# A change to a kernel

A Trainium2 kernel in raw Bass. Each change is traced through the code before it is run; then its result is given, and at the end why.

## The inputs

From the reference program:

~~~python
D_MODEL = 1024
BATCH = 1
SEQ = 512
DEPTH = 2
DEC_BATCH = 8
DEC_SEQ = 8
PAST_LEN = 2048
PAGE_SIZE = 128
D_MIX = D_MODEL
RET_HEADS = 4
RET_DK = D_MIX // 2 // RET_HEADS
RET_DV = RET_DK
RET_WIDTH = RET_HEADS * RET_DV
RET_CHUNK = 128
MLA_HEADS = 4
MLA_NOPE = 128
MLA_ROPE = 64
MLA_DV = (D_MIX - RET_WIDTH) // MLA_HEADS
MLA_WIDTH = MLA_HEADS * MLA_DV
Q_RANK = 384
KV_RANK = 256
MLA_SCALE = (MLA_NOPE + MLA_ROPE) ** -0.5
ATTN_BLOCK = 128
ROPE_BASE = 10000.0
EPS = 1e-6
GN_EPS = 1e-5
NEG_INF = -1e30
IN_COLS = 2 * RET_HEADS * RET_DK + 2 * RET_WIDTH + Q_RANK + KV_RANK + MLA_ROPE + MLA_WIDTH
kernel_name = "hymba_retention_mla_decode_step"
_drawn_inputs = setup_inputs
def setup_inputs(seed: int = 0) -> dict:
    key = jax.random.key(seed)
    ks = jax.random.split(key, 24)
    f32 = jnp.float32
    n_pages = PAST_LEN // PAGE_SIZE
    n_used = DEC_BATCH * n_pages
    n_pool = n_used + n_used // 4
    def nrm(k, shape, scale):
        return jax.random.normal(k, shape, f32) * scale
    def gain(k, n):
        return 1.0 + 0.02 * jax.random.normal(k, (DEPTH, n), f32)
    page_table = jax.random.permutation(ks[0], n_pool)[:n_used].reshape(DEC_BATCH, n_pages).astype(jnp.int32)
    return {
        "x_prompt": nrm(ks[1], (BATCH, SEQ, D_MODEL), 1.0),
        "x_sample": nrm(ks[2], (DEC_BATCH, DEC_SEQ, D_MODEL), 1.0),
        "cache_ckv": nrm(ks[3], (DEPTH, n_pool, PAGE_SIZE, KV_RANK), 1.0),
        "cache_kpe": nrm(ks[4], (DEPTH, n_pool, PAGE_SIZE, MLA_ROPE), 1.0),
        "state_ret": nrm(ks[5], (DEPTH, DEC_BATCH, RET_HEADS, RET_DK, RET_DV), 0.5),
        "page_table": page_table,
        "norm_w": gain(ks[6], D_MODEL),
        "w_in": nrm(ks[7], (DEPTH, D_MODEL, IN_COLS), D_MODEL ** -0.5),
        "q_a_norm_w": gain(ks[8], Q_RANK),
        "w_qb": nrm(ks[9], (DEPTH, Q_RANK, MLA_HEADS * (MLA_NOPE + MLA_ROPE)), Q_RANK ** -0.5),
        "qn_w": gain(ks[10], MLA_NOPE),
        "qp_w": gain(ks[11], MLA_ROPE),
        "kv_a_norm_w": gain(ks[12], KV_RANK),
        "kp_w": gain(ks[13], MLA_ROPE),
        "w_kb": nrm(ks[14], (DEPTH, KV_RANK, MLA_HEADS * MLA_NOPE), KV_RANK ** -0.5),
        "kn_w": gain(ks[15], MLA_NOPE),
        "w_vb": nrm(ks[16], (DEPTH, KV_RANK, MLA_HEADS * MLA_DV), KV_RANK ** -0.5),
        "ret_gn_w": gain(ks[17], RET_WIDTH),
        "w_out": nrm(ks[18], (DEPTH, D_MIX, D_MODEL), D_MIX ** -0.5),
    }
def setup_inputs(seed=0):
    import zlib
    import numpy as np
    out = dict(_drawn_inputs(seed))
    spreads = {}
    factors = {'cache_ckv': 2.788,
     'cache_kpe': 5.388,
     'q_a_norm_w': 8.0,
     'qn_w': 8.0,
     'qp_w': 8.0,
     'kv_a_norm_w': 2.865,
     'kp_w': 2.754,
     'kn_w': 8.0,
     'ret_gn_w': 4.887}
    for name, (base, spread) in spreads.items():
        noise = np.random.default_rng([zlib.crc32(name.encode()), seed]).standard_normal(out[name].shape)
        drawn = base * np.exp(spread * noise) if base else spread * noise
        out[name] = __import__('jax').numpy.asarray(drawn.astype(out[name].dtype))
    for name, factor in factors.items():
        out[name] = (out[name] * factor).astype(out[name].dtype)
    return out
~~~

## The kernel

This version passes the check below. Parts that the changes do not touch are left out, as marked.

~~~python
import numpy as np
import concourse.bass as bass
from concourse import mybir
from concourse.alu_op_type import AluOpType as ALU
FP32 = mybir.dt.float32
FP32R = mybir.dt.float32r
INT32 = mybir.dt.int32
ACT = mybir.ActivationFunctionType
AX = mybir.AxisListType
P = 128
DEPTH, D, SEQ = 2, 1024, 512
NB, NT = 8, 8
PAGE, NPAGE, POOL = 128, 16, 160
H, DK = 4, 128
ROPE, QR, KVR = 64, 384, 256
TILES = SEQ // P + 1
S_TILE = TILES - 1
ST = NB * NT
TOK = SEQ + ST
DC = D // P
KC = KVR // P
QC = QR // P
HW = H * DK
C_K, C_V, C_GR, C_QL = HW, 2 * HW, 3 * HW, 4 * HW
C_C = C_QL + QR
C_KPE = C_C + KVR
C_GA = C_KPE + ROPE
H0 = 2 * D
COLS = C_GA + HW
NG = 8
GW = COLS // NG
OG = (0, 344, 684, 1024)
SCALE = float((DK + ROPE) ** -0.5)
EPS, GN_EPS, NEG = 1e-6, 1e-5, -1e30
PAIRS = NPAGE // 2
HALF = NPAGE // 2
# ... lines 37 to 39 left out
HQ = H * NT
GROUPS = P // HQ
LOG_G = np.log1p(-np.exp2(-5.0 - np.arange(H, dtype=np.float32))).astype(np.float32)
def rows(t):
    return ST if t == S_TILE else P
def constants():
# ... lines 46 to 54 left out
    place = np.stack([p, p % NT], 1).astype(np.float64) + 1.0
# ... lines 56 to 72 left out
    parts = [("ident", np.eye(P)), ("neg_half", np.full((P, 1), -0.5)), ("fold", fold), ("pick", pick), ("ones", np.ones((P, P))), ("causal", causal), ("future", future),
             ("step_mask", step_mask), ("new_mask", new_mask), ("own", own), ("cos_r", cr), ("sin_r", sr),
             ("cos_a", ca), ("sin_a", sa), ("decay", decay), ("chunk_decay", chunk_decay),
             ("key_mean", np.tile([[1.0 / DK, EPS]], (P, 1)))]
# ... lines 77 to 84 left out
def build(nc, x_prompt, x_sample, cache_ckv, cache_kpe, state_ret, page_table, norm_w, w_in, q_a_norm_w,
          w_qb, qn_w, qp_w, kv_a_norm_w, kp_w, w_kb, kn_w, w_vb, ret_gn_w, w_out, const,
          y_prompt, y_sample, ckv_p, kpe_p, ret_p, ckv_s, kpe_s, ret_s):
    base = [(nc.sbuf_base + 63) // 64 * 64]
    def place(name, shape, dt=FP32, at=base):
        n = 4 * int(np.prod(shape[1:]))
        tensor = nc.alloc_sbuf_tensor_at(name, shape, dt, offset=at[0])
        at[0] += (n + 31) // 32 * 32
        return tensor
    z = place("z", [P, TILES, COLS])
    cst = place("cst", [P, CONST.shape[1]])
    def const_view(name):
        a, n = PLACE[name]
        return cst[:, a:a + n]
    ident, ones, neg_half = const_view("ident"), const_view("ones"), const_view("neg_half")
# ... lines 100 to 106 stand in the diff
    qp_b = place("qp_b", [P, ROPE])
    kp_b = place("kp_b", [P, ROPE])
    qk_w = place("qk_w", [P, 2])
    qkn_w = place("qkn_w", [P, 1])
    wqb = place("wqb", [P, QC, H * (DK + ROPE)])
    wkb = place("wkb", [P, KC, HW])
    SMALL_END = base[0]
    wq_hi = place("wq_hi", [P, KC, HQ + HW + HQ], FP32R)
    wq_lo = place("wq_lo", [P, KC, HQ + HW + HQ], FP32R)
    wvb = place("wvb", [P, KC, HW])
# ... lines 117 to 122 stand in the diff
    S0_AT = END - 4 * H * NB * DK
    KP_AT = S0_AT - 4 * NPAGE * ROPE
    HT_AT = END - 2 * 4 * DC * SEQ
    at = [HT_AT]
    hT_lo = place("hT_lo", [P, DC, SEQ], FP32R, at)
    hT_hi = place("hT_hi", [P, DC, SEQ], FP32R, at)
    at = [A0]
    hT_s = place("hT_s", [P, DC, 2 * ST], FP32R, at)
    RAW_AT = at[0]
    raw = place("raw", [P, 4, 2, GW], FP32, at)
    W0_AT = at[0]
    w_hi, w_lo = [], []
    for par in range(2):
        w_hi.append(place(f"w_hi{par}", [P, DC, GW], FP32R, at))
        w_lo.append(place(f"w_lo{par}", [P, DC, GW], FP32R, at))
    W1_AT = W0_AT + 2 * 4 * DC * GW
# ... lines 139 to 141 left out
    at = [NORM_AT]
    w0_hi = place("w0_hi", [P, DC, N0], FP32R, at)
    w0_lo = place("w0_lo", [P, DC, N0], FP32R, at)
# ... lines 145 to 183 left out
    S = place("S", [P, H, DK], FP32, at)
# ... lines 185 to 231 left out
    ps = nc.alloc_psum_tensor("ps", [P, 8, 512], FP32)
    layer_sems = []
    def sem(name, per_layer=True):
        s = nc.alloc_semaphore(name)
        if per_layer:
            layer_sems.append(s)
        return s
    NBLK = H * S_TILE
    TURN_AFTER = (-1, 1, 4, 8, 11)
    BANK = (1, 2, 3, 4, 6)
    X_BANKS = (0, 5, 7)
    Y_BANKS = (0, 5)
    OUT_ORDER = [(0, 0), (0, 1), (0, 2), (0, 3), (1, 0), (0, S_TILE), (1, 1), (1, 2), (1, 3), (1, S_TILE)] \
        + [(2, t) for t in range(TILES)]
    NTH = {gt: i + 1 for i, gt in enumerate(OUT_ORDER)}
    N_OUT = len(OUT_ORDER)
    LAST_TILES = (0, 1, 2, S_TILE, 3)
    def nth(g, t, L):
        if g == 2 and L + 1 == DEPTH:
            return N_OUT - TILES + 1 + LAST_TILES.index(t)
        return NTH[g, t]
# ... lines 253 to 256 left out
    W_PAR = (None, 1, 0)
    W0_AT_PAIR = (0, 2, 3)
    def mix_tile(k):
        return S_TILE if k == 0 else k - 1
    engines = ("tensor", "scalar", "vector", "gpsimd")
# ... lines 262 to 269 stand in the diff
    cleared = sem("cleared", False)
    x_sq, x_rs, x_normed, x_turned, x_hi, x_lo = (sem(n) for n in
        ("x_squared", "x_inv_root", "x_normed", "x_turned", "x_hi_kept", "x_lo_kept"))
    w_hi_ok, w_lo_ok, z_in_psum, z_kept = (sem(n) for n in
        ("w_hi_ready", "w_lo_ready", "z_in_psum", "z_kept"))
    pads_ok = sem("pads_zero")
    lat_sq, lat_rs, lat_ok, gr_tanh, gr_ok, gate_tanh, gate_ok = (sem(n) for n in
        ("latents_squared", "latents_inv_root", "latents_ready", "ret_gates_tanh", "ret_gates_ready",
         "gates_tanh", "gates_ready"))
    lat_turned, lat_kept, q_ps, q_sq, q_ss, qn_rs, qp_rs, qp_scaled, qp_ok, q_ok, q_turned, qp_turned, q_kept, qp_kept = (sem(n) for n in
        ("latents_turned", "latents_kept", "q_in_psum", "q_squared", "q_summed", "qn_inv_root", "qp_inv_root",
         "qp_scaled", "qp_ready", "qn_ready", "qn_turned", "qp_turned", "qn_kept", "qp_kept"))
    v_ps, k_ps, k_sq, k_ss, k_rs, k_ok, k_turned, k_kept, v_kept = (sem(n) for n in
        ("v_in_psum", "k_in_psum", "k_squared", "k_summed", "k_inv_root", "k_normed", "k_turned", "k_kept", "v_kept"))
    wkbT_ps, wkbT_kept, absorb_ps, absorb_kept, snew_ps, wkb_hi_ok, qkn_ok = (sem(n) for n in
        ("wkbT_in_psum", "wkbT_kept", "absorbed_in_psum", "absorbed_kept", "new_scores_in_psum",
         "wkb_hi_ready", "qkn_ready"))
    rope2, rope_mix, roped, r_turned, r_kept, a_ps, a_ok, o_ps, kvs_ps, s_ok, r_mean, r_rs, r_norm, y_ret = (
        sem(n) for n in
# ... lines 289 to 291 left out
    qs_ps, qs_kept, vm_ok, up_ps, up_ok, up_scaled = (sem(n) for n in
        ("step_read_in_psum", "step_read_kept", "step_v_masked", "step_update_in_psum",
         "step_state_added", "step_state_scaled"))
    sc_ps, sc_max, p_ok, pT_ps, pT_kept, po_ps, po_ok = (sem(n) for n in
        ("attn_scores_in_psum", "attn_max_ready", "attn_probs_ready", "attn_probs_turned",
         "attn_probs_kept", "attn_out_in_psum", "attn_y_ready"))
    c_turned, c_hi_ok, c_lo_ok, kp_turned, kpT_ok, kk_ps, kk_sq, kk_kept, kk_ss, kk_rs = (sem(n) for n in
        ("page_latents_turned", "page_hi_kept", "page_lo_kept", "page_kpe_turned", "page_kpe_kept",
         "page_keys_in_psum", "page_keys_squared", "page_scores_kept", "page_keys_summed", "page_inv_root"))
    qs_ok, rp_ps, rp_kept, ds_ok, m1_ok, m1_turned, m2_ok, mb_ps, sh_ok, pr_ok = (sem(n) for n in
        ("sequence_queries_beside_w", "rotary_scores_in_psum", "rotary_scores_kept", "half_scores_ready",
         "max_over_tiles", "max_turned", "max_diagonal", "max_spread", "scores_shifted", "probs_ready"))
    den_ok, den_ps, pv_ps, pv_all, on_ok, ot_ps, pv_ok = (sem(n) for n in
        ("denominators_summed", "denominators_turned", "latents_attended_a_quarter", "latents_attended", "latents_divided",
         "attended_turned", "attended_kept"))
    dy_ps = sem("decode_v_in_psum")
# ... lines 308 to 314 stand in the diff
                    y_ready, y_turned, y_hi, y_lo, out_ps, x_new, out_s_moved] + raw_in + page_in
    OUTS = 8
    X_OUTS = 6
    SMALL = 10
    block_cm = nc.Block()
    block = block_cm.__enter__()
    def zc(t, c0, n):
        return z[0:rows(t), t, c0:c0 + n]
    @block.sync
    def _(sp):
        yp_t = y_prompt[0].rearrange("(t p) d -> p t d", p=P)
        ys_t = y_sample.rearrange("b t d -> (b t) d")
        w_in_t = w_in.rearrange("l (c p) n -> l p c n", p=P)
        w_out_t = w_out.rearrange("l (c p) n -> l p c n", p=P)
# ... lines 329 to 336 stand in the diff
        def load_small(l):
            spread(gn_b[:, :], ret_gn_w, l, HW, wsmall_in)
            spread(qa_b[:, :], q_a_norm_w, l, QR, wsmall_in)
            spread(kva_b[:, :], kv_a_norm_w, l, KVR, wsmall_in)
            spread(qp_b[:, :], qp_w, l, ROPE, wsmall_in)
            spread(kp_b[:, :], kp_w, l, ROPE, wsmall_in)
            for n, w in enumerate((qn_w, kn_w)):
                row = w[l:l + 1, :] if isinstance(l, int) else w[bass.ds(l, 1), :]
                sp.dma_start(qk_w[:, n:n + 1], row.rearrange("l (p o) -> (l p) o", o=1)).then_inc(wsmall_in, 16)
            for dst, w in ((wqb, w_qb), (wkb, w_kb), (wvb, w_vb)):
                sp.dma_start(dst[:, :, :], w.rearrange("l (c p) n -> l p c n", p=P)[l]).then_inc(wsmall_in, 16)
        def load_x(t):
            src = x_sample.rearrange("b t d -> (b t) d") if t == S_TILE else x_prompt[0, t * P:(t + 1) * P, :]
            sp.dma_start(zc(t, 0, D), src).then_inc(x_in[t], 16)
# ... lines 351 to 357 stand in the diff
        sp.dma_start(cst[:, FIRST:], const[:, FIRST:]).then_inc(const_in, 16)
        sp.dma_start(pages[:, :], page_table.rearrange("b n -> (b n)").rearrange("(o n) -> o n", o=1))\
            .then_inc(pages_in, 16)
        load_small(0)
        sp.wait_ge(pages_in, 16)
        for L in range(DEPTH):
            for g in range(1, NG):
                for k in range(4):
                    sp.wait_ge(w_lo_ok, N_W * L + g * 4 + (k - 3))
                    sp.dma_start(raw[:, k, :, :], w_in_t[L][:, 2 * k:2 * k + 2, g * GW:(g + 1) * GW])\
                        .then_inc(raw_in[k], 16)
            sp.wait_ge(z_in_psum, NG * TILES)
            for h in range(H):
                sp.dma_start(S0[:, h, :, :], state_ret[L:L + 1, :, h, :, :]
                             .rearrange("l b k e -> k (l b) e")).then_inc(s0_in, 16)
            sp.wait_ge(lat_ok, TILES)
            sp.dma_start(ckv_p[L:L + 1, 0, :, :].rearrange("l (t p) k -> p (l t) k", p=P),
                           z[:, 0:S_TILE, C_C:C_C + KVR]).then_inc(out_done, 16)
            sp.dma_start(kpe_p[L:L + 1, 0, :, :].rearrange("l (t p) k -> p (l t) k", p=P),
                           kpe[:, 0:S_TILE, :]).then_inc(out_done, 16)
            sp.dma_start(ckv_s[L:L + 1, :, :, :].rearrange("l b t k -> (l b t) k"),
                           zc(S_TILE, C_C, KVR)).then_inc(out_done, 16)
            sp.dma_start(kpe_s[L:L + 1, :, :, :].rearrange("l b t k -> (l b t) k"),
                           kpe[0:ST, S_TILE, :]).then_inc(out_done, 16)
            for h in range(H):
                sp.wait_ge(up_scaled, h + 1)
                sp.dma_start(ret_s[L:L + 1, :, h, :, :].rearrange("l b k e -> k (l b) e"),
                             S0[:, h, :, :]).then_inc(out_done, 16)
# ... lines 386 to 401 left out
            sp.wait_ge(out_done, 16 * OUTS * (L + 1))
# ... lines 403 to 405 left out
            sp.dma_start(ret_p[L:L + 1, 0, :, :, :].rearrange("l h k e -> k (l h) e"),
                         S[:, :, :]).then_inc(state_out, 16)
            sp.wait_ge(po_ok, NBLK)
            sp.wait_ge(y_ret, TILES)
            sp.wait_ge(state_out, 16 * (L + 1))
            for k in range(4):
                sp.dma_start(wout0[:, k, :, :], w_out_t[L][:, 2 * k:2 * k + 2, 0:N0]).then_inc(wout0_in, 16)
# ... lines 413 to 418 left out
            sp.dma_start(z[:, 0:S_TILE, 0:D], old_p).then_inc(xold_in, 16)
            sp.dma_start(z[0:ST, S_TILE, 0:D], old_s).then_inc(xold_in, 16)
            load_seq(3, 1, 1)
            for k in range(4):
                sp.dma_start(wout1[:, k, :, :], w_out_t[L][:, 2 * k:2 * k + 2, OG[1]:OG[2]]).then_inc(wout1_in, 16)
            if L + 1 < DEPTH:
                sp.wait_ge(ds_ok, 2 * NB * L + 1)
                for s in layer_sems:
                    if s not in running_sems:
# ... lines 428 to 434 left out
            for k in range(4):
                sp.dma_start(raw[:, k, :, 0:n], w_out_t[L][:, 2 * k:2 * k + 2, OG[2]:OG[3]]).then_inc(raw_in[k], 16)
            def store(g):
                cols = slice(OG[g], OG[g + 1])
                sp.wait_ge(x_new, N_OUT * L + NTH[g, S_TILE])
                sp.dma_start(yp_t[:, :, cols], z[:, 0:S_TILE, cols]).then_inc(x_out, 16)
# ... lines 441 to 447 stand in the diff
                    sp.wait_ge(w_lo_ok, N_W * L + 4 * (NG + 2) + k + 1)
                    sp.dma_start(raw[:, k, :, :], w_in_t[L + 1][:, 2 * k:2 * k + 2, 0:GW]).then_inc(raw_in[k], 16)
            else:
                store(0)
            store(1)
            if L + 1 < DEPTH:
                store(2)
        for t in LAST_TILES:
            sp.wait_ge(x_new, N_OUT * (DEPTH - 1) + nth(2, t, DEPTH - 1))
            dst = ys_t[:, OG[2]:OG[3]] if t == S_TILE else yp_t[:, t, OG[2]:OG[3]]
            sp.dma_start(dst, zc(t, OG[2], OG[3] - OG[2])).then_inc(x_out, 16)
        sp.wait_ge(x_out, 16 * (X_OUTS * DEPTH - 2 + TILES))
    @block.tensor
    def _(pe):
# ... lines 462 to 466 left out
        def tile_products(out, t, w_h, w_l, chunks=range(DC), w0=None):
            for c in chunks:
                if w0 is not None and c % 2 == 0:
                    pe.wait_ge(w_lo_ok, w0 + c // 2 + 1)
                if t == S_TILE:
                    pe.matmul(out, hT_s[:, c, :], w_h(c), start=c == 0, stop=False)
                    m = pe.matmul(out, hT_s[:, c, :], w_l(c), start=False, stop=c == DC - 1)
                else:
                    rows_t = slice(t * P, (t + 1) * P)
# ... lines 476 to 496 stand in the diff
                halves = (range(DC // 2), range(DC // 2, DC)) if g == 0 and t == 0 else (range(DC),)
# ... lines 498 to 503 stand in the diff
            if L == 0:
                x_turn(0)
            for t in range(TILES):
                if t >= 1 and t + 1 < TILES:
                    x_turn(t + 1)
                tile_product(0, t)
            for g in range(1, NG):
                pe.wait_ge(w_lo_ok, N_W * L + g * 4 + 4)
                for t in range(TILES):
                    tile_product(g, t)
            def latents(t):
# ... lines 515 to 518 left out
                else:
                    pe.wait_ge(z_kept, (NG - 1) * TILES + 1)
                for c in range(KC):
                    pe.transpose(ps[:, 0, c * P:c * P + n], zc(t, C_C + c * P, P), ident[0:n, 0:n])
                pe.transpose(ps[0:ROPE, 0, KC * P:KC * P + n], kpe[0:n, t, :], ident[0:n, 0:n])
                for c in range(QC):
                    m = pe.transpose(ps[:, 1, c * P:c * P + n], zc(t, C_QL + c * P, P), ident[0:n, 0:n])
                m.then_inc(lat_turned, 1)
            def v_project(t):
# ... lines 528 to 530 left out
                else:
                    pe.wait_ge(z_kept, (NG - 1) * TILES + 2)
# ... lines 533 to 577 left out
            def turn_wkb():
                pe.wait_ge(z_kept, (NG - 1) * TILES + S_TILE)
# ... lines 580 to 919 left out
            def y_turn(t):
# ... lines 921 to 923 left out
                for half in range(2):
# ... lines 925 to 931 left out
                    c0 = C_GA if half else C_GR
# ... lines 933 to 943 left out
            def out_begin(g, t):
                if g == 0:
                    if t == 0:
                        pe.wait_ge(w_lo_ok, N_W * L + 4 * (NG + 1))
# ... lines 948 to 954 left out
                else:
                    if t == 0:
                        pe.wait_ge(w_lo_ok, N_W * L + 4 * (NG + g + 1))
                    pe.wait_ge(x_new, N_OUT * L + NTH[g - 1, t])
                out_chunks(g, t, range(DC // 2))
            def out_end(g, t):
                out_chunks(g, t, range(DC // 2, DC)).then_inc(out_ps, 1)
# ... lines 962 to 997 left out
            for t in range(1, TILES):
                out_product(1, t)
            if L + 1 < DEPTH:
                for t in range(S_TILE):
                    out_product(2, t)
                pe.wait_ge(fresh, L + 1)
                x_turn(0)
                out_product(2, S_TILE)
            else:
                for t in LAST_TILES:
# ... lines 1008 to 1016 stand in the diff
                act.activation(hT_s[:, cs, 0:ST] if t == S_TILE else hT_hi[:, cs, t * P:t * P + n],
# ... lines 1018 to 1023 stand in the diff
                    act.wait_ge(x_in[t], 16)
                else:
                    act.wait_ge(x_new, N_OUT * (L - 1) + NTH[2, t])
# ... lines 1027 to 1034 stand in the diff
                        act.wait_ge(z_in_psum, (g - 1) * TILES)
# ... lines 1036 to 1057 stand in the diff
                split(0)
                square_x(0)
# ... lines 1060 to 1067 stand in the diff
            for t in range(3, TILES):
                keep_x_hi(t)
            split(1)
            if L:
                act.wait_ge(x_out, 16 * X_OUTS * L)
            def split_keys():
                act.wait_ge(wsmall_in, 16 * SMALL * (L + 1))
                act.activation(wq_hi[:, :, HQ:HQ + HW], wkb[:, :, :], ACT.Copy).then_inc(wkb_hi_ok, 1)
            def gates_r(t):
                act.wait_ge(z_kept, 5 * TILES + t + 1)
                if t >= 2:
                    act.wait_ge(gr_ok, t - 1)
                act.activation(gate_r[0:rows(t), t % 2, :], zc(t, C_GR, HW), ACT.Tanh, scale=0.5).then_inc(gr_tanh, 1)
            for g in range(2, NG):
                move_z(g - 2)
                split(g)
# ... lines 1084 to 1088 left out
            for t in range(TILES):
                n = rows(t)
                act.wait_ge(z_kept, (NG - 2) * TILES + t + 1)
                for k, (c0, w) in enumerate(((C_QL, QR), (C_C, KVR), (C_KPE, ROPE))):
                    act.activation(ps[0:n, X_BANKS[k], 0:w], zc(t, c0, w), ACT.Square,
                                   accum_out=stat[0:n, k * 8 + t:k * 8 + t + 1]).then_inc(lat_sq, 1)
                act.drain()
            move_z(NG - 1)
            def keep_wkbT():
                act.wait_ge(wkbT_ps, 1)
                act.activation(wkbT[:, :, :].rearrange("p h (c k) -> p (h c k)", c=KC),
                               ps[:, 3:5, :].rearrange("p b n -> p (b n)"), ACT.Copy).then_inc(wkbT_kept, 1)
            def tanh(t):
                n = rows(t)
                act.wait_ge(z_kept, (NG - 1) * TILES + t + 1)
                if t >= 2:
                    act.wait_ge(gate_ok, t - 1)
                act.activation(gate[0:n, t % 2, :], zc(t, C_GA, HW), ACT.Tanh, scale=0.5).then_inc(gate_tanh, 1)
            def keep_latents(t):
# ... lines 1108 to 1112 left out
                act.activation(cT[:, t % 2, :, 0:n],
                               ps[:, 0, 0:KC * P].rearrange("p (c n) -> p c n", c=KC)[:, :, 0:n],
                               ACT.Copy).then_inc(lat_kept, 1)
                act.activation(qlT[:, t % 2, :, 0:n],
                               ps[:, 1, 0:QC * P].rearrange("p (c n) -> p c n", c=QC)[:, :, 0:n],
                               ACT.Copy).then_inc(lat_kept, 1)
                act.activation(kpeT[0:ROPE, t * P:t * P + n], ps[0:ROPE, 0, KC * P:KC * P + n], ACT.Copy)\
                    .then_inc(lat_kept, 1)
            def keep_v(t):
                act.wait_ge(v_ps, t + 1)
                act.activation(V[:, t, :], ps[:, 2, :], ACT.Copy).then_inc(v_kept, 1)
# ... lines 1124 to 1137 left out
            def keep_k(t):
                act.wait_ge(k_turned, t + 1)
                act.activation(knT[:, :, t * P:(t + 1) * P],
                               ps[:, 2, :].rearrange("p (h n) -> p h n", h=H), ACT.Copy).then_inc(k_kept, 1)
            def keep_q(t):
# ... lines 1143 to 1146 left out
                act.activation(qnT[:, t % 2, :, 0:n],
                               ps[:, 5, :].rearrange("p (h n) -> p h n", h=H)[:, :, 0:n],
                               ACT.Copy, scale=qkn_w[:, 0:1]).then_inc(q_kept, 1)
            def keep_qp(t):
# ... lines 1151 to 1159 left out
                else:
                    if t >= 2:
                        act.wait_ge(sc_ps, H * (t - 1))
                    act.activation(qpT[0:ROPE, t % 2, :, 0:n], src, ACT.Copy).then_inc(qp_kept, 1)
            def keep_absorbed():
                act.wait_ge(absorb_ps, 1)
                for c in range(KC):
                    act.activation(qt32[:, c, :, :, :].rearrange("p b h q -> p h b q"),
                                   ps[:, 2, c * H * ST:(c + 1) * H * ST].rearrange("p (h b q) -> p h b q", h=H, b=NB),
                                   ACT.Copy).then_inc(absorb_kept, 1)
# ... lines 1170 to 1284 left out
            def first_rotary_keys():
                act.wait_ge(kp_turned, S1 * PAIRS + 1)
                act.activation(kpT[:, 0, :], ps[:, 7, 0:P], ACT.Copy).then_inc(kpT_ok, 1)
# ... lines 1288 to 1293 left out
            def keep_pair(n, q, first):
# ... lines 1295 to 1301 left out
                act.activation(kpT[:, par, :], ps[:, 5, 0:P], ACT.Copy).then_inc(kpT_ok, 1)
            def square_pair(n, seq, b, q, first):
# ... lines 1304 to 1306 left out
                for j in range(2):
# ... lines 1308 to 1311 left out
                    act.activation(nope[:, b, 2 * q + j, :], src, ACT.Copy).then_inc(kk_kept, 1)
                act.wait_ge(rp_ps, n + 1)
                act.activation(rot[:, b, 2 * q:2 * q + 2, :].rearrange("p n c -> p (n c)"), ps[:, 6, 0:2 * HQ],
                               ACT.Copy).then_inc(rp_kept, 1)
# ... lines 1316 to 1318 left out
            def split_out(g, chunks=range(4)):
                n = OG[g + 1] - OG[g]
                for k in chunks:
                    if k == 0 and g == 0:
                        act.wait_ge(wout0_in, 16 * 4 * (L + 1))
                    if k == 0 and g == 1:
                        act.wait_ge(wout1_in, 16 * 4 * (L + 1))
# ... lines 1326 to 1331 left out
                    dst = w0_hi if g == 0 else w_hi[W_PAR[g]]
                    act.activation(dst[:, 2 * k:2 * k + 2, 0:n], src, ACT.Copy).then_inc(w_hi_ok, 1)
            def move_out(g, L):
                act.wait_ge(out_ps, N_OUT * L + nth(g, S_TILE, L))
                if g:
                    act.wait_ge(x_new, N_OUT * L + NTH[g - 1, S_TILE])
                n_cols = OG[g + 1] - OG[g]
                act.activation(out_s[:, 0:n_cols], ps[ST:P, BANK[S_TILE], 0:n_cols], ACT.Copy).then_inc(out_s_moved, 1)
# ... lines 1340 to 1369 left out
            move_out(0, L)
            split_out(2)
            move_out(1, L)
            if L + 1 == DEPTH:
# ... lines 1374 to 1382 stand in the diff
                cs = slice(4 * half, 4 * half + 4)
                hi_t = hT_s[:, cs, 0:ST] if t == S_TILE else hT_hi[:, cs, t * P:t * P + n]
                lo_t = hT_s[:, cs, ST:2 * ST] if t == S_TILE else hT_lo[:, cs, t * P:t * P + n]
                dve.scalar_tensor_tensor(
                    out=lo_t, in0=ps[:, banks[u % len(banks)], :].rearrange("p (c n) -> p c n", c=4)[:, :, 0:n],
                    scalar=scale, in1=hi_t.bitcast(FP32), op0=ALU.mult, op1=ALU.subtract).then_inc(kept, 1)
        dve.memset(stat[:, :], 0.0)
        dve.drain()
# ... lines 1391 to 1410 stand in the diff
                    dve.wait_ge(z_in_psum, TILES * g + t + 1)
                    dst = z[0:n, t, g * GW:(g + 1) * GW]
                    if t == S_TILE:
# ... lines 1414 to 1448 stand in the diff
            if L:
                dve.wait_ge(x_out, 16 * X_OUTS * L)
            def rope_cos(t):
# ... lines 1452 to 1454 left out
                dve.tensor_tensor(rope_t(t)[0].rearrange("p h a k -> p (h a) k"), src,
                                  tab.to_broadcast((n, 4 * H, DK // 2)), ALU.mult)
            def rope_mix_qk(t):
# ... lines 1458 to 1461 left out
                dve.tensor_tensor(q[:, :, 0, :], t1[:, :, 0, :], t2[:, :, 1, :], ALU.subtract)
                dve.tensor_tensor(q[:, :, 1, :], t1[:, :, 1, :], t2[:, :, 0, :], ALU.add).then_inc(rope_mix, 1)
            def rope_tiles(*tiles):
                dve.drain()
                for t in tiles:
                    rope_cos(t)
                dve.drain()
                for t in tiles:
                    rope_mix_qk(t)
                dve.drain()
            def gates_r(t):
# ... lines 1473 to 1476 left out
                dve.drain()
                dve.tensor_tensor(zc(t, C_GR, HW), zc(t, C_GR, HW), gn_b[0:n, :], ALU.mult).then_inc(gr_ok, 1)
# ... lines 1479 to 1493 left out
            dve.wait_ge(wsmall_in, 16 * SMALL * (L + 1))
            dve.scalar_tensor_tensor(out=qkn_w[:, :], in0=qk_w[:, 0:1], scalar=SCALE, in1=qk_w[:, 1:2],
                                     op0=ALU.mult, op1=ALU.mult).then_inc(qkn_ok, 1)
# ... lines 1497 to 1505 left out
            half = ROPE // 2
            def latents(t):
# ... lines 1508 to 1512 left out
                dve.drain()
# ... lines 1514 to 1518 left out
                dve.drain()
                dve.tensor_tensor(kpe[0:n, t, 0:half], kpe_t[0:n, 0, t, 0:half], kpe_t[0:n, 1, t, half:ROPE], ALU.subtract)
                dve.tensor_tensor(kpe[0:n, t, half:ROPE], kpe_t[0:n, 0, t, half:ROPE], kpe_t[0:n, 1, t, 0:half], ALU.add)
                dve.drain()
# ... lines 1523 to 1528 left out
            def sum_q(t):
# ... lines 1530 to 1533 left out
                dve.drain()
                dve.sem_inc(q_ss, 1)
            def sum_k(t):
                dve.wait_ge(k_sq, t + 1)
                dve.tensor_reduce(stat[0:rows(t), 32:36], ksq_p[0:rows(t), :, :], AX.X, ALU.add).then_inc(k_ss, 1)
# ... lines 1539 to 1652 left out
            def beside_w(seq, b):
                c0 = b * (HQ + HW)
# ... lines 1655 to 1769 left out
            def sum_pair(n, b, q):
                dve.wait_ge(kk_sq, n * 2 + 2)
                hs, k = divmod(q, PAIRS // 2)
                c0 = HQ * (1 - b)
# ... lines 1774 to 1776 left out
            def half_scores(s, b, hs):
                dve.wait_ge(rp_kept, s * PAIRS + (hs + 1) * (PAIRS // 2))
                dve.wait_ge(kk_rs, s * PAIRS + (hs + 1) * (PAIRS // 2))
                half = slice(hs * HALF, (hs + 1) * HALF)
# ... lines 1781 to 1822 left out
            def split_out(g, chunks=range(4)):
                n = OG[g + 1] - OG[g]
                for k in chunks:
                    dve.wait_ge(w_hi_ok, N_W * L + 4 * (NG + g) + k + 1)
                    src = (wout0[:, k, :, :], wout1[:, k, :, :], raw[:, k, :, 0:n])[g]
                    hi, lo = (w0_hi, w0_lo) if g == 0 else (w_hi[W_PAR[g]], w_lo[W_PAR[g]])
                    dve.tensor_tensor(lo[:, 2 * k:2 * k + 2, 0:n], src, hi[:, 2 * k:2 * k + 2, 0:n].bitcast(FP32),
                                      ALU.subtract).then_inc(w_lo_ok, 1)
            def keep_y_lo(t):
                keep_lo(t, Y_BANKS, y_turned, y_hi, N_Y * L, y_lo, 0.5)
            def x_add(g, t, L):
                n = rows(t)
                n_cols = OG[g + 1] - OG[g]
                dve.wait_ge(out_ps, N_OUT * L + nth(g, t, L))
                x = zc(t, OG[g], n_cols)
                if t == S_TILE:
                    dve.wait_ge(out_s_moved, 3 * L + g + 1)
                    dve.tensor_tensor(x, out_s[:, 0:n_cols], x, ALU.add)
                    dve.drain()
                dve.tensor_tensor(x, ps[0:n, BANK[t], 0:n_cols], x, ALU.add).then_inc(x_new, 1)
# ... lines 1843 to 1891 left out
            dve.wait_ge(xold_in, 32 * (L + 1))
# ... lines 1893 to 1908 left out
            if L + 1 == DEPTH:
# ... lines 1910 to 1912 left out
    def _(pool):
        def inv_root(dst, src, tmp, n, mean, eps, done, rows_=P):
            pool.tensor_scalar(tmp, src, mean, eps, ALU.mult, ALU.add)
            pool.drain()
            nh = neg_half[0:rows_, 0:1]
            shape = dst.shape
            if len(shape) == 3:
                nh = nh.rearrange("p (a b) -> p a b", a=1)
            m = pool.tensor_tensor(dst, tmp, nh.to_broadcast(tuple(shape)), ALU.pow)
            if done is not None:
                m.then_inc(done, 1)
        pool.wait_ge(ident_in, 16)
        pool.wait_ge(cleared, 1)
        for L in range(DEPTH):
            if L:
# ... lines 1928 to 1934 stand in the diff
                if t >= 2:
                    pool.wait_ge(rope_mix, t - 1)
                src = z[0:n, t, 0:2 * HW].rearrange("p (a k) -> p a k", k=DK // 2)
                tab = const_view("sin_r")[0:n, t * 64:(t + 1) * 64].rearrange("p (o k) -> p o k", o=1)
                pool.tensor_tensor(rope_t(t)[1].rearrange("p h a k -> p (h a) k"), src,
                                   tab.to_broadcast((n, 4 * H, DK // 2)), ALU.mult).then_inc(rope2, 1)
            def decay_qk(t):
# ... lines 1942 to 1946 left out
                pool.tensor_tensor(q, q, dec.to_broadcast((n, 2 * H, DK)), ALU.mult).then_inc(roped, 1)
# ... lines 1948 to 1955 left out
            for t in range(TILES):
# ... lines 1957 to 1960 left out
                pool.drain()
# ... lines 1962 to 1971 left out
            def rope_q(t):
                n = rows(t)
                half = ROPE // 2
# ... lines 1975 to 1982 left out
                pool.drain()
# ... lines 1984 to 1999 left out
            def ret_y(k):
                t = mix_tile(k)
                pool.wait_ge(r_norm, k + 1)
                pool.tensor_tensor(zc(t, C_GR, HW), zc(t, C_GR, HW), on[0:rows(t), :], ALU.mult).then_inc(y_ret, 1)
            def step_mask(h):
# ... lines 2005 to 2008 left out
                pool.tensor_tensor(vm[0:ST, :, :], v.to_broadcast((ST, GROUPS, DK)),
                                   own.to_broadcast((ST, GROUPS, DK)), ALU.mult).then_inc(vm_ok, 1)
            def pads():
                pool.memset(qp_s[:, :, :, :, :], 0.0)
                pool.drain()
                pool.memset(qpT[ROPE:P, :, :, :], 0.0)
                pool.memset(kpeT[ROPE:P, :], 0.0)
                pool.drain()
# ... lines 2017 to 2095 left out
~~~

## The check

Each version is built for the chip and then run in the instruction-level simulator with its race detector on. The run must end, and the outputs must be finite and agree with the reference within bounds. A version can fail by a data race, a semaphore race, a deadlock, NaN or inf, wrong values, a read of memory that it has not written, or a refusal by the build. The simulator fills memory that was never written with NaN and refuses most reads of bytes that still belong to an earlier tile. The race detector takes semaphore waits and drains, with what follows from them, as order. Queue order serves between TensorE's matmuls and transposes, except in the row-tile case below; on another engine it does not order a compute instruction's write after an earlier compute instruction's read, whatever the distance. It also counts as data races, when nothing orders them, two engines on one PSUM bank and 32-partition quadrant, reads included; two matmuls from different row tiles of one tiling mode into one bank and quadrant; and two Pool instructions in which different Q7 cores both read or both write the same 16 partitions, the cores being counted from each operand's start partition. A wait on an engine's compute instruction covers its earlier compute instructions. Most reads of SBUF or PSUM bytes last written under another tensor's name are refused, padding included.

## Change 1, to the kernel above

~~~diff
--- before.py
+++ after.py
@@ -100,7 +100,7 @@
     fold = const_view("fold")
     pick = const_view("pick")
     NORM_AT = base[0]
-    norm_b = place("norm_b", [P, D])
+    base[0] += 4 * D
     gn_b = place("gn_b", [P, HW])
     qa_b = place("qa_b", [P, QR])
     kva_b = place("kva_b", [P, KVR])
@@ -117,6 +117,9 @@
     pages = place("pages", [1, NB * NPAGE], INT32)
     stat = place("stat", [P, 48])
     rstat = place("rstat", [P, 48])
+    x_root = place("x_root", [P, TILES])
+    norm8 = nc.alloc_sbuf_tensor_at("norm8", [DEPTH * DC, P], FP32, offset=NORM_AT)
+    normT = place("normT", [P, DEPTH * DC])
     pool_tmp = place("pool_tmp", [P, 48])
     A0 = base[0]
     END = nc.sbuf_usable_end // 64 * 64
@@ -262,8 +265,9 @@
     fresh = sem("layer_counts_cleared", False)
     ident_in, const_in, pages_in = sem("identity_in", False), sem("const_in", False), sem("pages_in", False)
     x_in = [sem(f"x_in{t}", False) for t in range(TILES)]
-    norm_in, wsmall_in, xold_in, s0_in, wout0_in, wout1_in = (sem(n) for n in
-        ("norm_w_in", "wsmall_in", "xold_in", "s0_in", "wout0_in", "wout1_in"))
+    norm_in, norm_turned, norm_ok = sem("norm_w_in", False), sem("norm_w_turned", False), sem("norm_w_ready", False)
+    wsmall_in, xold_in, s0_in, wout0_in, wout1_in = (sem(n) for n in
+        ("wsmall_in", "xold_in", "s0_in", "wout0_in", "wout1_in"))
     raw_in = [sem(f"raw_in{k}") for k in range(4)]
     page_in = [sem(f"page_in{k}") for k in range(2 * QUARTERS)]
     out_done, state_out, x_out = sem("out_done"), sem("state_out"), sem("x_out", False)
@@ -308,7 +312,7 @@
     z_s_moved, out_s_moved = sem("z_sample_lo_moved"), sem("out_sample_lo_moved")
     y_ready, y_turned, y_hi, y_lo, out_ps, x_new = (sem(n) for n in
         ("y_ready", "y_turned", "y_hi_kept", "y_lo_kept", "out_in_psum", "x_new_ready"))
-    running_sems = [out_done, state_out, norm_in, wsmall_in, xold_in, wout0_in, wout1_in, w_hi_ok, w_lo_ok,
+    running_sems = [out_done, state_out, wsmall_in, xold_in, wout0_in, wout1_in, w_hi_ok, w_lo_ok,
                     c_turned, c_hi_ok, c_lo_ok, kp_turned, kpT_ok, kk_ps, kk_sq, kk_kept, kk_ss, kk_rs,
                     qs_ok, rp_ps, rp_kept, ds_ok, m1_ok, m1_turned, m2_ok, mb_ps, sh_ok, pr_ok,
                     den_ok, den_ps, pv_ps, pv_all, on_ok, ot_ps, pv_ok, dy_ps,
@@ -329,8 +333,6 @@
         def spread(dst, src, l, n, done):
             row = src[l:l + 1, :] if isinstance(l, int) else src[bass.ds(l, 1), :]
             sp.dma_start(dst, row.to_broadcast((P, n))).then_inc(done, 16)
-        def load_norm(l):
-            spread(norm_b[:, :], norm_w, l, D, norm_in)
         def load_w_in(l):
             for k in range(4):
                 sp.dma_start(raw[:, k, :, :], w_in_t[l][:, 2 * k:2 * k + 2, 0:GW]).then_inc(raw_in[k], 16)
@@ -351,7 +353,7 @@
         FIRST = P + 1
         load_x(0)
         sp.dma_start(cst[:, 0:FIRST], const[:, 0:FIRST]).then_inc(ident_in, 16)
-        load_norm(0)
+        sp.dma_start(norm8[:, :], norm_w.rearrange("l (c p) -> (l c) p", p=P)).then_inc(norm_in, 16)
         load_w_in(0)
         for t in range(1, TILES):
             load_x(t)
@@ -441,7 +443,6 @@
                 sp.dma_start(ys_t[:, cols], z[0:ST, S_TILE, cols]).then_inc(x_out, 16)
             if L + 1 < DEPTH:
                 sp.wait_ge(out_ps, N_OUT * L + NTH[0, S_TILE])
-                load_norm(L + 1)
                 load_small(L + 1)
                 store(0)
                 for k in range(4):
@@ -476,21 +477,29 @@
                     m = product(out, (hT_hi[:, c, rows_t], hT_lo[:, c, rows_t]), (w_h(c), w_l(c)), c == 0, c == DC - 1)
             return m
         pe.wait_ge(ident_in, 16)
+        pe.wait_ge(norm_in, 16)
+        pe.transpose(ps[:, 6, 0:DEPTH * DC], norm8[:, :], ident[0:DEPTH * DC, 0:DEPTH * DC]).then_inc(norm_turned, 1)
         for L in range(DEPTH):
             def x_turn(t):
                 n = rows(t)
-                pe.wait_ge(x_normed, t + 1)
+                if t == S_TILE:
+                    pe.wait_ge(x_normed, 1)
+                elif L == 0:
+                    pe.wait_ge(x_in[t], 16)
+                else:
+                    pe.wait_ge(x_new, N_OUT * (L - 1) + nth(2, t, L - 1))
+                c0 = H0 if t == S_TILE else 0
                 for half in range(2):
                     u = 2 * t + half
                     if u >= 3:
                         pe.wait_ge(x_lo, u - 2)
                     for c in range(4):
-                        m = pe.transpose(ps[:, X_BANKS[u % 3], c * P:c * P + n], zc(t, H0 + (4 * half + c) * P, P),
+                        m = pe.transpose(ps[:, X_BANKS[u % 3], c * P:c * P + n], zc(t, c0 + (4 * half + c) * P, P),
                                          ident[0:n, 0:n])
                     m.then_inc(x_turned, 1)
             def tile_product(g, t):
                 if g == 0:
-                    pe.wait_ge(x_lo, 2 * (t + 1))
+                    pe.wait_ge(x_lo, 2 * t + 1 if t == 0 else 2 * (t + 1))
                 else:
                     pe.wait_ge(z_kept, (g - 1) * TILES + t + 1)
                 w = (g + L) % 2
@@ -498,6 +507,7 @@
                 for chunks in halves:
                     if chunks[0]:
                         x_turn(1)
+                        pe.wait_ge(x_lo, 2)
                     m = tile_products(ps[:, BANK[t], 0:GW], t, lambda c: w_hi[w][:, c, :], lambda c: w_lo[w][:, c, :],
                                       chunks, w0=N_W * L if g == 0 and t == 0 else None)
                 m.then_inc(z_in_psum, 1)
@@ -1008,9 +1018,9 @@
                     out_product(2, t)
     @block.scalar
     def _(act):
-        def keep_hi(t, banks, turned, n0, kept, scale):
+        def keep_hi(t, banks, turned, n0, kept, scale, halves=range(2)):
             n = rows(t)
-            for half in range(2):
+            for half in halves:
                 u = 2 * t + half
                 act.wait_ge(turned, n0 + u + 1)
                 cs = slice(4 * half, 4 * half + 4)
@@ -1018,6 +1028,9 @@
                                ps[:, banks[u % len(banks)], :].rearrange("p (c n) -> p c n", c=4)[:, :, 0:n],
                                ACT.Copy, scale=scale).then_inc(kept, 1)
         act.wait_ge(cleared, 1)
+        act.wait_ge(norm_turned, 1)
+        act.activation(normT[:, :], ps[:, 6, 0:DEPTH * DC], ACT.Copy).then_inc(norm_ok, 1)
+        act.drain()
         for L in range(DEPTH):
             def square_x(t):
                 if L == 0:
@@ -1027,8 +1040,8 @@
                 act.activation(zc(t, D, D), zc(t, 0, D), ACT.Square, accum_out=stat[0:rows(t), t:t + 1])
                 act.drain()
                 act.sem_inc(x_sq, 1)
-            def keep_x_hi(t):
-                keep_hi(t, X_BANKS, x_turned, 0, x_hi, 1.0)
+            def keep_x_hi(t, halves=range(2)):
+                keep_hi(t, X_BANKS, x_turned, 0, x_hi, 1.0, halves)
             def split(g, chunks=range(4)):
                 for k in chunks:
                     if k == 0 and g >= 2:
@@ -1036,22 +1049,26 @@
                     if k == 0 and g < 2 and L:
                         act.wait_ge(out_ps, N_OUT * (L - 1) + NTH[1 + g, S_TILE])
                     act.wait_ge(raw_in[k], 16 * (N_RAW * L + g + 1))
-                    act.activation(w_hi[(g + L) % 2][:, 2 * k:2 * k + 2, :], raw[:, k, :, :], ACT.Copy)\
-                        .then_inc(w_hi_ok, 1)
+                    for j in range(2):
+                        c = 2 * k + j
+                        m = act.activation(w_hi[(g + L) % 2][:, c, :], raw[:, k, j, :], ACT.Copy,
+                                           scale=normT[:, L * DC + c:L * DC + c + 1])
+                    m.then_inc(w_hi_ok, 1)
             def move_z(g):
                 act.wait_ge(z_in_psum, TILES * g + TILES)
                 act.activation(z[0:ST, S_TILE, g * GW:(g + 1) * GW], ps[ST:P, BANK[S_TILE], 0:GW], ACT.Copy)\
                     .then_inc(z_s_moved, 1)
             if L == 0:
+                keep_x_hi(0, (0,))
+                split(0, (0,))
+                keep_x_hi(0, (1,))
+                split(0, (1, 2, 3))
                 square_x(0)
-                split(0, (0, 1))
-                keep_x_hi(0)
-                split(0, (2, 3))
+                keep_x_hi(1)
                 square_x(1)
+                keep_x_hi(2)
                 square_x(2)
-                keep_x_hi(1)
                 square_x(3)
-                keep_x_hi(2)
                 square_x(S_TILE)
             else:
                 act.wait_ge(fresh, L)
@@ -1060,8 +1077,8 @@
                 square_x(1)
                 square_x(2)
                 keep_x_hi(0)
+                move_out(2, L - 1)
                 square_x(3)
-                move_out(2, L - 1)
                 keep_x_hi(1)
                 square_x(S_TILE)
                 keep_x_hi(2)
@@ -1374,9 +1391,9 @@
                 move_out(2, L)
     @block.vector
     def _(dve):
-        def keep_lo(t, banks, turned, hi, n0, kept, scale):
+        def keep_lo(t, banks, turned, hi, n0, kept, scale, halves=range(2)):
             n = rows(t)
-            for half in range(2):
+            for half in halves:
                 u = 2 * t + half
                 dve.wait_ge(turned, n0 + u + 1)
                 dve.wait_ge(hi, n0 + u + 1)
@@ -1391,20 +1408,23 @@
         dve.sem_inc(cleared, 2)
         dve.memset(z[ST:P, S_TILE, :], 0.0)
         for L in range(DEPTH):
-            def norm(t):
-                n = rows(t)
-                dve.wait_ge(x_rs, t + 1)
-                dve.scalar_tensor_tensor(out=zc(t, H0, D), in0=zc(t, 0, D), scalar=rstat[0:n, t:t + 1],
-                                         in1=norm_b[0:n, :], op0=ALU.mult, op1=ALU.mult).then_inc(x_normed, 1)
+            def norm_sample():
+                dve.wait_ge(x_rs, TILES)
+                dve.tensor_scalar(zc(S_TILE, H0, D), zc(S_TILE, 0, D), x_root[0:ST, S_TILE:TILES], None, ALU.mult)\
+                    .then_inc(x_normed, 1)
             def split(g, chunks=range(4)):
                 w = (g + L) % 2
                 for k in chunks:
                     dve.wait_ge(w_hi_ok, N_W * L + 4 * g + k + 1)
-                    dve.tensor_tensor(w_lo[w][:, 2 * k:2 * k + 2, :], raw[:, k, :, :],
-                                      w_hi[w][:, 2 * k:2 * k + 2, :].bitcast(FP32), ALU.subtract)\
-                        .then_inc(w_lo_ok, 1)
-            def keep_x_lo(t):
-                keep_lo(t, X_BANKS, x_turned, x_hi, 0, x_lo, 1.0)
+                    for j in range(2):
+                        c = 2 * k + j
+                        m = dve.scalar_tensor_tensor(out=w_lo[w][:, c, :], in0=raw[:, k, j, :],
+                                                     scalar=normT[:, L * DC + c:L * DC + c + 1],
+                                                     in1=w_hi[w][:, c, :].bitcast(FP32),
+                                                     op0=ALU.mult, op1=ALU.subtract)
+                    m.then_inc(w_lo_ok, 1)
+            def keep_x_lo(t, halves=range(2)):
+                keep_lo(t, X_BANKS, x_turned, x_hi, 0, x_lo, 1.0, halves)
             def keep_z(g, tiles=range(TILES)):
                 for t in tiles:
                     n = rows(t)
@@ -1414,35 +1434,29 @@
                         dve.wait_ge(z_s_moved, g + 1)
                         dve.tensor_tensor(dst, ps[0:n, BANK[t], 0:GW], dst, ALU.add).then_inc(z_kept, 1)
                     else:
-                        dve.tensor_scalar(dst, ps[0:n, BANK[t], 0:GW], 1.0, None, ALU.mult).then_inc(z_kept, 1)
+                        if g == 0:
+                            dve.wait_ge(x_rs, t + 1)
+                        dve.tensor_scalar(dst, ps[0:n, BANK[t], 0:GW], x_root[:, t:t + 1], None, ALU.mult)\
+                            .then_inc(z_kept, 1)
             if L == 0:
-                dve.wait_ge(norm_in, 16)
-                norm(0)
-                split(0, (0, 1))
-                keep_x_lo(0)
-                split(0, (2, 3))
-                norm(1)
-                norm(2)
+                dve.wait_ge(norm_ok, 1)
+                keep_x_lo(0, (0,))
+                split(0, (0,))
+                keep_x_lo(0, (1,))
+                split(0, (1, 2, 3))
                 keep_x_lo(1)
-                norm(3)
                 keep_x_lo(2)
-                norm(S_TILE)
             else:
                 dve.wait_ge(fresh, L)
                 split(0)
-                dve.wait_ge(norm_in, 16 * (L + 1))
                 x_add(2, 1, L - 1)
-                norm(0)
                 x_add(2, 2, L - 1)
-                norm(1)
                 x_add(2, 3, L - 1)
                 keep_x_lo(0)
-                norm(2)
                 x_add(2, S_TILE, L - 1)
                 keep_x_lo(1)
-                norm(3)
-                norm(S_TILE)
                 keep_x_lo(2)
+            norm_sample()
             for t in range(3, TILES):
                 keep_x_lo(t)
             split(1)
@@ -1928,7 +1942,7 @@
                 pool.wait_ge(fresh, L)
             for t in range(TILES):
                 pool.wait_ge(x_sq, t + 1)
-                inv_root(rstat[:, t:t + 1], stat[:, t:t + 1], pool_tmp[:, t:t + 1], 1, 1.0 / D, EPS, x_rs)
+                inv_root(x_root[:, t:t + 1], stat[:, t:t + 1], pool_tmp[:, t:t + 1], 1, 1.0 / D, EPS, x_rs)
             def rope_sin(t):
                 n = rows(t)
                 pool.wait_ge(z_kept, 2 * TILES + t + 1)
~~~

### Trace

1. Hunks in order.
- `norm_b` goes; its 4096 bytes at `NORM_AT` stay reserved.
- New `x_root` [128,5], `norm8` [16,128] at `NORM_AT`, `normT` [128,16].
- `norm_in`, `norm_turned`, `norm_ok` are not per-layer; `norm_in` leaves `running_sems`.
- SP: one DMA of `norm_w` into `norm8`; `load_norm` removed.
- PE: transpose into `ps[:, 6, 0:16]`; `x_turn` reads raw x (columns 0:1024) for prompt tiles; `x_lo` waits split for tile 0.
- ACT: copies `normT`; `split` scales by `normT`; squares reordered; `move_out(2, L-1)` moves before `square_x(3)`.
- DVE: `norm` becomes `norm_sample`; `split` becomes `scalar_tensor_tensor`; `keep_z` scales by `x_root`.
- Pool: `inv_root` writes `x_root`.

2. The `normT` chain. The DMA increments `norm_in` by 16, PE waits 16 and `ident_in`, the transpose increments `norm_turned`, ACT waits 1, copies, increments `norm_ok` and drains; DVE waits `norm_ok` 1. Row `l*8+c`, column p of `norm8` is `norm_w[l, c*128+p]`, so `normT[p, L*8+c]` matches weight row `(c p)`. The source rows are contiguous. The pointer scalars are SBUF fp32 at partition 0, like `raw` and `w_hi`. Bank 6 is `BANK[4]`: `tile_product(0,4)` follows `x_lo` 10, which follows `x_hi` 10, later on ACT than the copy. That closes the bank.

3. `norm8` shares bytes with `w0_hi`. `w0_hi` is written by `split_out(0)` late in the layer, after `norm_turned` and on ACT; `norm8` is read once only. The names cause no trouble.

4. Arithmetic. z = rstd·(x @ (norm·W)) for prompt tiles; for the sample tile rstd is applied in `norm_sample` and `keep_z` adds unscaled. `w_lo` = raw·norm − hi. Both layers agree with the old formula. `x_root` rows 64:128 of column 4 come from `stat`, which the memset cleared; only `0:ST` is read.

5. Deadlock, layer 0? ACT: hi(0,half 0) needs `x_turned` 1; PE gives 1 and 2 after `x_in[0]`. DVE raises `x_lo` 1, `w_lo_ok` 1, `x_lo` 2, `w_lo_ok` 2..4. PE chunks 0..3 need `x_lo` 1 and `w_lo_ok` 1, 2; `x_turn(1)`: u=2 is free, u=3 waits `x_lo` 1; then `x_lo` 2, `w_lo_ok` 3, 4. At t=1 `x_turn(2)` waits `x_lo` 2, 3; at t=2 `x_turn(3)` waits 4, 5, and the product waits 6. ACT's `keep_x_hi(2)` needs `x_turned` 5, 6, given at t=1. The squares need only DMAs; `x_sq` reaches 5, `x_rs` 5, `x_normed` 1, then DVE `keep_x_lo(3)` gives 7, 8. At t=3 `x_turn(4)` waits `x_normed` 1, `x_lo` 6, 7. No cycle forms.

6. Removed waits. DVE's `norm(t)` read z[t, 0:1024] under `x_rs` t+1; `keep_z` now waits `x_rs` t+1 at g=0, covering `square_x(t)`'s read of x and its junk write to columns 1024:2048 before any `keep_z` overwrites them. PE's read of x in `x_turn(t)` precedes `tile_product(0,t)`, whose `z_in_psum` gates `keep_z(0,t)`; completion of the transposes is also carried by `x_turned`→`x_lo`. For the sample tile, `move_z(0)` writes z[0:64,4,0:GW] after `z_in_psum` 5, behind `x_normed` 1, and after the drain in `square_x`. `memset(z[ST:P, S_TILE])` touches other partitions. These hold.

7. Layer 1, semaphore clearing. SP clears per-layer semaphores that are not running after `ds_ok` reaches 2·8·0+1, then presumably raises `fresh`; those lines are left out. PE's `x_turn(0)` closure for the next layer runs at the tail of layer L, after `pe.wait_ge(fresh, L + 1)`. Which L does it see? The call stands inside the loop body of L=0:
`for t in range(S_TILE): out_product(2, t)`, `pe.wait_ge(fresh, L + 1)`, `x_turn(0)`, `out_product(2, S_TILE)`.
With L=0 and t=0 the branch taken is `elif L == 0: pe.wait_ge(x_in[t], 16)`. That semaphore is not per-layer and has stood at 16 since the first load, so the wait passes at once. The old code waited `x_normed` 1, which followed `x_new` through `x_sq` and `x_rs`.

8. What does that `x_turn(0)` read? `zc(0, 0..1023)`, the new x. DVE writes it in `x_add(g, 0, 0)`: columns 0:344, 344:684, 684:1024, with `x_new` values NTH (0,0)=1, (1,0)=5, (2,0)=11. What has PE waited for? `out_begin(2,t)` waits `x_new` NTH[1,t]: 5, 7, 8, 9 for t=0..3. So the columns below 684 are covered, and the highest value before `x_turn(0)` is 9. The wait on 10 comes later, in `out_product(2, 4)`. Value 11 is needed for columns 684:1024, read by chunk 5 (640:768) through chunk 7 in half 1.

9. Does `fresh` carry the order? It is raised in the SP block that follows `sp.wait_ge(ds_ok, 2*NB*L + 1)` and precedes the DMAs of `w_out` columns `OG[2]:OG[3]` into `raw`. Those weights feed `split_out(2)`, then `out_product(2,0)`, then `x_add(2,0,0)`. If `fresh` is raised in that clearing block, it comes before the write, and cannot cover it. Lines 428 to 434 are left out; the printed SP waits afterwards reach `x_new` 6 and 10 only (`store(0)`, `store(1)`), and `store(2)` waits 15, which needs `out_product(2,4)` behind PE's `fresh` wait and so cannot precede it. DVE also waits `fresh` before `x_add(2,1,0)`.

10. Waits inside `x_turn(0)`: u=0, 1 are below 3, so none. `x_add(2,0,0)` is not in the layer-1 prologue, so it stands in DVE's tail (left out), gated by `out_ps` 11. DVE's write of z[:,0,684:1024] and PE's transposes both follow `out_product(2,0)`, with no printed semaphore between them. The Trainium skill, "Trainium Architecture — The Big Picture", states that engines synchronize only through semaphores. This is an unordered write and read of SBUF. On most timings the add finishes first, so values may be right, but the order is absent on every schedule.

11. Remaining layer-1 places. `x_turn(1..3)` in the L=1 body wait `x_new` 0+nth(2,t,0) = 12, 13, 14, correct. ACT `move_out(2,0)` waits `out_ps` 15, given right after `x_turn(0)`; DVE `x_add(2,4,0)` then yields 15 for `square_x(4)`. `x_normed` is per-layer and reaches 1. Banks 0 and 5 in `x_turn(0)` were last read by `keep_y_lo`, before the out products that PE ran. `split(0)` uses `normT` columns 8:16. The growth of 32+64 bytes is small.

12. Weighing. Layer 0's front orders correctly and no cycle appears. The first fault on printed lines is the layer-boundary `x_turn(0)`, which takes the `L == 0` branch and reads columns 684:1024 of tile 0 having waited for `x_new` 9 where 11 is needed. The race detector should report it at the end of layer 0. An unseen wait in the out-projection lines or before `fresh` could close it; a data race is forecast.

Verdict before the run: it fails with a data race (chance of passing: 13 in 100).

### Result

The version failed with a data race.

~~~text
RaceCondition: Single-core race (core 0)
READ(z_49) without proper synchronization with prior op WRITE(z_49) which is DVE instruction #685, but this READ is only synchronized with DVE instructions through #682.
Prior Instruction I-15277 : DVE TensorTensor wait:S[out_in_psum]>=11 out=[dt.float32@z_49_set+684:[[16320, 128], [1, 340]]] in=[dt.float32@ps_set+512:[[4096, 128], [1, 340]], dt.float32@z_49_set+684:[[16320, 128], [1, 340]]] op=AluOpType.add  update:S[x_new_ready]++1
Current Instruction I-8308 :  PE Matmult out=[dt.float32@ps_set+2688:[[4096, 128], [1, 128]]] in=[dt.float32@cst_50_set:[[1883, 128], [1, 128]], dt.float32@z_49_set+640:[[16320, 128], [1, 128]]] start_tensor_calc=True stop_tensor_calc=True is_transpose=True tile_size=(128, 128) tile_position=(0, 0) 
~~~

## Trying a fix

Steps 7 to 10 found it: the PE read from `z_49` column 640 is chunk 5 of the tail's `x_turn(0)`, and DVE #685 is `x_add(2, 0, 0)` at column 684. PE needs `x_new` 11 before that call; waiting there leaves the first load's wait intact.

~~~diff
--- before.py
+++ after.py
@@ -1012,4 +1012,5 @@
                     out_product(2, t)
                 pe.wait_ge(fresh, L + 1)
+                pe.wait_ge(x_new, N_OUT * L + NTH[2, 0])
                 x_turn(0)
                 out_product(2, S_TILE)
~~~

The wait for `x_new` 11 puts all three column groups of tile 0 before the transposes. `x_new` keeps running across layers, and DVE #685 needs only `out_ps` 11, issued earlier by PE, so no cycle should form. Tiles 1 to 3 already wait for 12, 13 and 14. The remaining risk is a hidden layer 1 race or a value error from lines left out; neither shows in the printed code. Chance of passing: 88 in 100.

The patched version passed the check.

The run confirms that PE's wait for `x_new` 11 closes the race and that no other fault shows; the patched version was not run on a chip. The patch cures the fault. Half 0 of `x_turn(0)` reads columns 0:512, for which 5 would do, so that overlap with `x_add(2, 0, 0)` is given up. The `x_in` wait inside the call remains, already met. The hunks of change 1 were run only together.

## Why change 1 failed

The deciding rule is the check's: a read on one engine needs a wait that covers the other engine's write. In the old kernel `pe.wait_ge(x_normed, t + 1)` protected this call, reaching the add through `x_sq` and `x_rs`.

The hazard is real on a chip: the Trainium skill, "Trainium Architecture — The Big Picture", says engines order only through semaphores, so PE could transpose the old x in columns 684:1024; no run on a chip shows whether timing would expose it.

The trace in hindsight. Steps 7 and 8 decided it, and both hold.

Steps 7, 9 and 10 rested on left-out lines: where `fresh` is raised, and where `x_add(2, 0, 0)` stands on DVE. Step 11's "last read by `keep_y_lo`" also rested on unseen PE waits. Step 10's "On most timings the add finishes first" is not shown: the message names the add as the prior instruction in this run alone, and no printed line or message gives other timings of the two instructions. The message settles the doubt of step 12: neither `fresh` nor an unseen wait covers the write. The pass of the patched version agrees with steps 2 to 6 and 11 in their conclusions, without testing each reason alone. The trace named no second fault, and none showed.

To carry over. When a helper chooses its wait from the loop variable, check every call site, especially one at the tail of layer L that does the next layer's work. Work out which branch it takes and whether the waits passed by then cover the last write of the bytes it reads, directly or through other semaphores.
